# A change to a kernel

A Trainium2 kernel in raw Bass. Each change is traced through the code before it is run; then its result is given, and at the end why.

## The inputs

From the reference program:

~~~python
D_MODEL = 1024
BATCH = 1
SEQ = 256
DEPTH = 1
CHUNK = 64
RWKV_HEAD_DIM = 64
RWKV_WIDTH = D_MODEL
RWKV_HEADS = RWKV_WIDTH // RWKV_HEAD_DIM
CONV_WIDTH = D_MODEL
CONV_KERNEL = 31
DECAY_LORA = D_MODEL // 16
A_LORA = D_MODEL // 16
V_LORA = D_MODEL // 32
G_LORA = D_MODEL // 8
D_FF = -(-8 * D_MODEL // (3 * 256)) * 256
N_IN_COLS = 3 * RWKV_WIDTH + 2 * CONV_WIDTH + 2 * D_MODEL
RMS_EPS = 1e-6
LN_EPS = 1e-5
GN_EPS = 64e-5
DEPTH_2 = 2
N_MIXERS = 2
N_SSD = (DEPTH_2 + 1) // 2
N_FOX = DEPTH_2 // 2
EPS = 1e-6
SSD_EXPAND = 2
SSD_D_INNER = SSD_EXPAND * D_MODEL
SSD_HEAD_DIM = 64
SSD_HEADS = SSD_D_INNER // SSD_HEAD_DIM
SSD_GROUPS = 4
SSD_HPG = SSD_HEADS // SSD_GROUPS
SSD_STATE = 128
SSD_CONV = 4
SSD_CHUNK = 128
SSD_CONV_DIM = SSD_D_INNER + 2 * SSD_GROUPS * SSD_STATE
SSD_IN_DIM = SSD_D_INNER + SSD_CONV_DIM + SSD_HEADS
FOX_HEAD_DIM = 64
FOX_HEADS = D_MODEL // FOX_HEAD_DIM
FOX_D = FOX_HEADS * FOX_HEAD_DIM
FOX_IN_DIM = 4 * FOX_D + FOX_HEADS
def setup_inputs(seed=0):
    out = dict(first_inputs(seed))
    for name, value in second_inputs(seed + 1).items():
        if name != "x":
            out[name + "_2"] = value
    return out
def setup_inputs(seed=0):
    import zlib
    import numpy as np
    out = dict(_drawn_inputs(seed))
    spreads = {}
    factors = {'decay_w1': 4.08,
     'decay_w2': 4.126,
     'k_k': 2.744,
     'gn_b': 8.0,
     'conv_b': 4.208,
     'conv_ln_b': 8.0,
     'mix_norm_g_2': 6.533,
     'ffn_norm_g_2': 8.0,
     'ssd_conv_b_2': 7.052,
     'ssd_d_2': 145.309,
     'ssd_norm_g_2': 8.0,
     'fox_b_f_2': 12.407,
     'fox_q_norm_g_2': 88.845,
     'fox_k_norm_g_2': 34.262,
     'ffn_conv_b_2': 8.0,
     'final_norm_g_2': 22.673}
    for name, (base, spread) in spreads.items():
        noise = np.random.default_rng([zlib.crc32(name.encode()), seed]).standard_normal(out[name].shape)
        drawn = base * np.exp(spread * noise) if base else spread * noise
        out[name] = __import__('jax').numpy.asarray(drawn.astype(out[name].dtype))
    for name, factor in factors.items():
        out[name] = (out[name] * factor).astype(out[name].dtype)
    return out
~~~

## The kernel

This version passes the check below. Parts that the changes do not touch are left out, as marked.

~~~python
from contextlib import ExitStack
import concourse.bass as bass
from concourse import mybir
F32 = mybir.dt.float32
F32R = mybir.dt.float32r
ALU = mybir.AluOpType
ACT = mybir.ActivationFunctionType
AX_X = mybir.AxisListType.X
P = 128
T = 256
D = 1024
KC = D // P
FF = 2816
FC = FF // P
UNIT_COLS = 512
M_PER_UNIT = UNIT_COLS // P
LOOKAHEAD = 3
EXP_MINUS_HALF = 0.6065306597126334
RMS_EPS, LN_EPS, GN_EPS = 1e-6, 1e-5, 64e-5
# ... lines 20 to 22 left out
CONV_TAPS = 31
SSD_INNER, SSD_HEADS, SSD_GROUPS, SSD_TAPS = 2048, 32, 4, 4
SSD_Z, SSD_XBC = SSD_INNER // P, (SSD_INNER + 2 * SSD_GROUPS * P) // P
FOX_HEADS = 16
# ... lines 27 to 34 stand in the diff
        g = u % self.k_split
        return sum(self.nkc[:g])
def params_of(a):
    out = []
# ... lines 39 to 45 stand in the diff
        n = flat.shape[0] // P
        out.append((name, n, flat.rearrange("(n p) -> n p", p=P)))
    return out
def build(nc, a, out):
    ctx = ExitStack()
    with ctx:
        sems = {}
        def sem(name):
            if name not in sems:
                sems[name] = ctx.enter_context(nc.semaphore(name))
            return sems[name]
        def sb(name, shape, dt=F32):
            return ctx.enter_context(nc.sbuf_tensor(name, shape, dt))
        raw = [sb(f"raw{i}", [P, KC, UNIT_COLS]) for i in range(2)]
        w_hi = [sb(f"w_hi{i}", [P, KC, P], F32R) for i in range(M_PER_UNIT)]
        w_lo = [sb(f"w_lo{i}", [P, KC, P], F32R) for i in range(M_PER_UNIT)]
        x_res = sb("x_res", [P, KC, T])
        x_hi_base = nc.sbuf_base
        x_hi = sb("x_hi", [P, KC, T], F32R)
        x_lo = sb("x_lo", [P, KC, T], F32R)
        sub_base = nc.sbuf_base
        sub = sb("sub", [P, 12, T])
        arena_base = nc.sbuf_base
        pj = sb("pj", [P, 96, T])
# ... lines 70 to 78 left out
        rstd = sb("rstd", [P, T])
# ... lines 80 to 139 left out
        act_hi = nc.alloc_sbuf_tensor_at("act_hi", [P, FC, T], F32R, offset=arena_base)
        act_lo = nc.alloc_sbuf_tensor_at("act_lo", [P, FC, T], F32R, offset=arena_base + FC * T * 4)
# ... lines 142 to 171 left out
        key_bias = [pj[:, 40:48, :].rearrange("p a b -> p (a b)").rearrange("p (h k) -> p h k", k=P),
                    pj[:, 80:96, :]]
        v_tok = pj[:, 48:56, :].rearrange("p a b -> p (a b)").rearrange("p (c f) -> p c f", c=2)
        NS, FOX_UNITS, O_GROUP = 4, 16, 4
        sc = [pj[:, 56 + 2 * i:58 + 2 * i, :] for i in range(NS)]
        pt = [pj[:, 64 + 2 * i:66 + 2 * i, :].rearrange("p a b -> p (a b)") for i in range(NS)]
        fox_stat = pj[:, 72, :].rearrange("p (s h) -> p s h", h=2 * FOX_UNITS)
        fox_w = pj[:, 73, 0:KC * FOX_HEADS].rearrange("p (k n) -> p k n", n=FOX_HEADS)
        def fox_unit(i):
            q, r = divmod(i, O_GROUP)
# ... lines 182 to 188 stand in the diff
            v = uv[c % 2][CHUNK:2 * CHUNK, :].rearrange("p (m r h v) -> p r m h v", m=2, r=4, h=2)
            return v[:, r].rearrange("p m h v -> p m (h v)")
        def u_out(r):
            return pb[4][quarter[r], 0:T].rearrange("p (m n) -> p m n", m=2)
        acs_dram = nc.dram_tensor("acs_dram", [3, SSD_HEADS, P], F32, kind="Internal").ap()
        sub_in = nc.dram_tensor("sub_in", [CHUNK, P, CHUNK], F32, kind="Internal").ap()
        cum_dram = nc.dram_tensor("cum_dram", [FOX_HEADS, T], F32, kind="Internal").ap()
        HALF = UNIT_COLS // 2
        halves = (slice(0, HALF), slice(HALF, UNIT_COLS))
        def cols(ap, first):
            v = ap.rearrange("(k p) n -> p k n", p=P)
            return lambda u: [(c, v[:, :, bass.ds(first + UNIT_COLS * u + c.start, HALF)]) for c in halves]
        def gate_up(g, up):
            parts = [w.rearrange("(k p) n -> p k n", p=P) for w in (g, up)]
            return lambda u: [(c, v[:, :, bass.ds(HALF * u, HALF)]) for c, v in zip(halves, parts)]
        def k_split(ap, nkc, parts):
            v = ap.rearrange("(k p) n -> p k n", p=P)
            def source(u):
# ... lines 207 to 212 stand in the diff
        up2, down2 = a["ffn_w_up_2"], a["ffn_w_down_2"]
        L = {}
        order = []
        def layer(name, sources, nkc, **kw):
            L[name] = Layer(name, sources, nkc, **kw)
            order.append(L[name])
        def lora_in(u):
            return [(slice(0, 64), a["decay_w1"][0].rearrange("(k p) n -> p k n", p=P)),
# ... lines 221 to 231 left out
        layer("down0", k_split(a["ffn_w_down"][0], down_kc, 3), down_kc * 2, k_split=3)
        layer("ssd_z", cols(a["ssd_w_in_2"][0], 0), [KC] * 4)
        layer("ssd_xbc", cols(a["ssd_w_in_2"][0], SSD_INNER), [KC] * 6)
        layer("ssd_out", k_split(a["ssd_w_out_2"][0], [8, 8], 2), [8, 8] * 2, k_split=2)
        layer("up1", gate_up(up2[0][:, 0:FF], up2[0][:, FF:2 * FF]), [KC] * 11)
        layer("down1", k_split(down2[0], down_kc, 3), down_kc * 2, k_split=3)
        layer("fox_qk", cols(a["fox_w_in_2"][0], 0), [KC] * 4)
        layer("fox_v", cols(a["fox_w_in_2"][0], 2 * D), [KC] * 2)
# ... lines 240 to 246 stand in the diff
        for ly in order:
            ly.u0, ly.item0, ly.evac0 = unit, item, evac
            ly.landed, ly.free = ([], []), ([], [])
            for u in range(len(ly)):
                s = unit % 2
# ... lines 252 to 258 stand in the diff
                if u % ly.k_split == ly.k_split - 1:
                    evac += M_PER_UNIT
            ly.item1, ly.evac1 = item, evac
        def units(eng, ly, body, lead=0):
            n = len(ly)
            pairs = (n - lead - 2) // 2 if n >= 6 and ly.k_split == 1 else 0
# ... lines 265 to 274 left out
        BANKS = M_PER_UNIT
# ... lines 276 to 280 left out
        def pe_layer(pe, ly, hi, lo, in_ready, in_base, hook=None, after_two=None, halfway=None, high_first=False):
            def body(u, p, last):
                part = u % ly.k_split if isinstance(u, int) else 0
                k0, nk = (ly.first_k(u), ly.nkc[u]) if isinstance(u, int) else (0, KC)
# ... lines 285 to 287 left out
                if halfway and isinstance(u, int) and u == 0:
# ... lines 289 to 291 left out
                    for k in range(nk):
# ... lines 293 to 295 left out
                        for m in range(done):
                            if k == 0:
                                pe.wait_ge(sem("w_lo_ready"), ly.item0 + m + 1)
# ... lines 299 to 301 left out
                            mm = pe.matmul(o, w_lo[m][:, k, :], hi[:, k, :], start=False, stop=k == nk - 1)
                            if k == nk - 1:
                                mm.then_inc(sem("block_done"), 1)
                if high_first and isinstance(u, int) and u == 0:
                    done = LOOKAHEAD
                    for m in range(done):
                        pe.wait_ge(sem("evac_done"), ly.evac0 + m + 1)
                        pe.wait_ge(sem("w_lo_ready"), ly.item0 + m + 1)
# ... lines 310 to 314 left out
                    for m in range(done):
                        for k in range(nk):
                            if m == 0:
                                pe.wait_ge(sem(in_ready), in_base + k + 1)
                            mm = pe.matmul(pb[m][:, 0:T], w_hi[m][:, k, :], lo[:, k, :], start=False, stop=k == nk - 1)
                        mm.then_inc(sem("block_done"), 1)
                    after_two()
                for m in range(done, M_PER_UNIT):
                    pe.wait_ge(sem("w_lo_ready"), ly.item0 + M_PER_UNIT * u + m + 1)
                    if first:
                        pe.wait_ge(sem("evac_done"), ly.evac0 + M_PER_UNIT * group + m + 1)
                    for k in range(nk):
                        if isinstance(u, int) and u < ly.k_split and m == 0:
                            pe.wait_ge(sem(in_ready), in_base + k0 + k + 1)
                        o = pb[m][:, 0:T]
                        pe.matmul(o, w_hi[m][:, k, :], hi[:, k0 + k, :], start=first and k == 0, stop=False)
                        pe.matmul(o, w_hi[m][:, k, :], lo[:, k0 + k, :], start=False, stop=False)
                        mm = pe.matmul(o, w_lo[m][:, k, :], hi[:, k0 + k, :], start=False, stop=final and k == nk - 1)
                    mm.then_inc(sem("block_done"), 1)
                    if after_two and not done and isinstance(u, int) and (u, m) == (0, 1):
                        after_two()
# ... lines 336 to 341 stand in the diff
            if m % (M_PER_UNIT // 2) == 0:
                half = m // (M_PER_UNIT // 2)
                act.wait_ge(sem(f"landed{s}{half}"), nth(ly, u, p, ly.landed[half]))
# ... lines 345 to 356 stand in the diff
                split(eng, ly, 0, 0, m)
        def split_next(split, eng, ly, nxt, u, p, m, last):
            if m + LOOKAHEAD < M_PER_UNIT:
                split(eng, ly, u, p, m + LOOKAHEAD)
            elif not last:
                split(eng, ly, u + 1, (p + 1) % 2, m + LOOKAHEAD - M_PER_UNIT)
            elif nxt:
                split(eng, nxt, 0, 0, m + LOOKAHEAD - M_PER_UNIT)
        def act_layer(act, ly, hook=None, lead=0, nxt=None, begin=None):
# ... lines 366 to 373 left out
        def dve_layer(dve, ly, out_block, hook=None, rest_last=False, nxt=None, begin=None, lead=0):
            def body(u, p, last):
                for m in range(M_PER_UNIT):
                    at_first = begin and isinstance(u, int) and u + m == 0
                    if not rest_last or at_first:
                        split_next(dve_rest, dve, ly, nxt, u, p, m, last)
                    if at_first:
                        begin()
                    if not isinstance(u, int) or u % ly.k_split == ly.k_split - 1:
                        dve.wait_ge(sem("block_done"), ly.item0 + M_PER_UNIT * u + m + 1 + BANKS)
                        out_block(u // ly.k_split if isinstance(u, int) else u, m)
                    if rest_last and not at_first:
                        split_next(dve_rest, dve, ly, nxt, u, p, m, last)
                    if hook:
                        hook(u, m)
            units(dve, ly, body, 2 if begin else lead)
        def par_col(name, i):
            c = col[name]
            return par[:, c + i:c + i + 1] if isinstance(i, int) else par[:, bass.ds(c + i, 1)]
        def tile(base, i):
            return pj[:, base + i, :]
        class Chain:
            def __init__(self, eng, name):
                self.eng, self.sem, self.n = eng, sem(name), 0
# ... lines 398 to 402 left out
            def link(self, ins):
                self.go(ins)
                self.sync()
        X_BASE = {0: 0, 1: 4 * KC, 2: 5 * KC, 3: 6 * KC, 4: 7 * KC, "fox": 8 * KC, 5: 9 * KC}
        RSTD_NORM, RSTD_BRANCH = (1, 3, 5, 6, 7, 8, 9), (2, 4)
# ... lines 408 to 416 left out
        def load_params(eng, tiles, signal, share=slice(None)):
            for t, p0, m, src in list(param_pieces(tiles))[share]:
                eng.dma_start(par_tok[p0:p0 + m, t, :], src).then_inc(sem(signal), 16)
# ... lines 420 to 426 left out
        def _(sp):
            sp.dma_start(x_tok, a["x"][0].rearrange("(c p) d -> p c d", p=P)).then_inc(sem("x_loaded"), 16)
            load_params(sp, range(1), "par_first", slice(0, PAR_SHARE))
            for ly in order:
                s0 = ly.u0 % 2
                def body(u, p, last):
# ... lines 433 to 439 stand in the diff
                            sp.wait_ge(sem("w_lo_ready"), ly.item0 + M_PER_UNIT * (u - 2) + M_PER_UNIT // 2 * (half + 1))
# ... lines 441 to 453 stand in the diff
                    sp.dma_start(heads_col[0:FOX_HEADS, 2:3], a["fox_b_f_2"][0].rearrange("(h a) -> h a", a=1)).then_inc(sem("small_loaded"), 16)
                    for h in range(2):
                        for i, name in enumerate(("fox_q_norm_g_2", "fox_k_norm_g_2")):
                            sp.dma_start(fox_g[64 * h:64 * h + 64, i:i + 1], a[name][0].rearrange("(d a) -> d a", a=1)).then_inc(sem("small_loaded"), 16)
                        sp.dma_start(d_rows[64 * h:64 * h + 64, :], a["ssd_d_2"][0].rearrange("(a h) -> a h", a=1).broadcast_to([64, SSD_HEADS])).then_inc(sem("small_loaded"), 16)
                if ly is order[0]:
                    for u in range(len(ly)):
                        if u == 2:
                            load_params(sp, range(1, par_tiles), "par_loaded")
                        body(u, u % 2, False)
                    for i, (n, rows) in enumerate((("decay_w2", slice(0, 64)), ("a_2", slice(64, 128)), ("g_2", slice(0, 128)))):
# ... lines 465 to 474 stand in the diff
            go, sync, link = ch.go, ch.sync, ch.link
            link(pool.memset(ident[:, :], 0.0))
            link(pool.affine_select(out=ident[:, :], in_=ident[:, :], compare_op=ALU.not_equal, fill=1.0, base=0,
# ... lines 478 to 502 left out
            def add_squares(n):
                def add(i, j):
                    link(pool.tensor_tensor(sub[:, i:i + 2, :], sub[:, i:i + 2, :], sub[:, j:j + 2, :], ALU.add))
                for i in (0, 4):
                    pool.wait_ge(sem("sq_ready"), KC * n + i + 4)
# ... lines 508 to 534 left out
            def decay_piece(i):
                c, hq = divmod(i, 8)
                src = acs_dram[c].rearrange("(a h) l -> a (h l)", a=1)[:, 4 * P * hq:4 * P * hq + 4 * P]
# ... lines 538 to 548 left out
            for h in range(2):
                src = acs_dram[2].rearrange("(a m t) l -> t a m l", a=1, t=2)[h]
# ... lines 551 to 568 left out
            silu_tiles(L["up2"], 2)
        @block.scalar
        def _(act):
# ... lines 572 to 574 left out
            def log_exp():
                act.preload_act_table_set("natural_log_exp_and_others")
# ... lines 577 to 581 left out
                    act.wait_ge(sem("x_ready"), KC * n + k + 1)
                    act.activation(x_hi[:, k, :], x_res[:, k, :], ACT.Copy, scale=par_col(name, o + k)).then_inc(sem("x_hi_ready"), 1)
                    if n and k:
                        act.activation(sub[:, k - 1, :], x_res[:, k - 1, :], ACT.Square).then_inc(sem("sq_ready"), 1)
# ... lines 586 to 588 left out
                    act.activation(sub[:, k, :], x_res[:, k, :], ACT.Square).then_inc(sem("sq_ready"), 1)
# ... lines 590 to 593 left out
                act.activation(rstd[:, :], rs[:, :], ACT.Exp, scale=-0.5).then_inc(sem("rstd_ready"), 1)
            def norm_root(n, bank=7):
                act.wait_ge(sem("ssq_done"), n + 1)
                inverse_root(bank)
# ... lines 598 to 600 left out
            def mix_keep(i, tiles):
                for k in tiles:
                    first = L["rk"].evac0 + KC * i if i < 2 else L["v"].evac0
                    act.wait_ge(sem("evac_done"), first + k + 1 + BANKS)
                    act.activation(slot((R, K, V)[i])[:, k, :], unmixed[i][:, k, :], ACT.Copy,
                                   scale=keep[:, KC * i + k:KC * i + k + 1]).then_inc(sem("mix_kept"), 1)
# ... lines 607 to 626 left out
            def lora_evac(f, dst, bias):
                for j in range(4):
# ... lines 629 to 631 left out
                    if bias:
                        go(act.activation(slot(dst)[:, 2 * j, :], bank[:, 0:T], ACT.Sigmoid, bias=par_col(bias, 2 * j)))
                        act.activation(slot(dst)[:, 2 * j + 1, :], bank[:, T:2 * T], ACT.Sigmoid,
                                       bias=par_col(bias, 2 * j + 1)).then_inc(sem("lora_ready"), 1)
# ... lines 636 to 640 left out
            def v_stages(u, m):
# ... lines 642 to 652 left out
                if i == 3:
                    sync()
                    act.wait_ge(sem("lora_ready"), 8)
                    for k in range(KC):
                        act.activation(rate_tmp[:, k, :], slot(A)[:, k, :], ACT.Identity, scale=par_col("k_a", k),
                                       bias=keep[:, 3 * KC + k:3 * KC + k + 1]).then_inc(sem("mix_kept"), 1)
# ... lines 659 to 763 left out
            def y_heads(u, m):
                if (u, m) == (0, 1):
                    act.wait_ge(sem("pool_stages"), GN_ROOTED)
                    for k in range(KC):
                        act.activation(slot(R)[:, k, :], slot(R)[:, k, :], ACT.Identity, scale=par_col("gn_w", k),
                                       bias=par_col("gn_b", k)).then_inc(sem("gn_root"), 1)
# ... lines 770 to 782 left out
            def branch_squares(i, first, tiles):
                for k in tiles:
                    act.wait_ge(sem("evac_done"), first + k + 1 + BANKS)
                    act.activation(sub[:, k, :], tile(64 if i else 0, k), ACT.Square).then_inc(sem("osq_ready"), 1)
# ... lines 787 to 798 left out
            def ffn(n, up, down, nxt=None, down_hook=None):
                src = g_tile if n == 0 else c_tile
                def sig(u, m):
                    if n == 0:
                        act.wait_ge(sem("evac_done"), up.evac0 + M_PER_UNIT * u + m + 1 + BANKS)
                    else:
                        act.wait_ge(sem("glu_gate"), FC * (n - 1) + 2 * u + m + 1)
                    act.activation(s_tile[m], src[m], ACT.Silu).then_inc(sem("glu_silu_raw"), 1)
                def head(u, m):
                    act.wait_ge(sem("evac_done"), up.evac0 + M_PER_UNIT * u + m + 3 + BANKS)
                    j = 2 * u + m
                    o = act_hi[:, j, :] if isinstance(u, int) else act_hi[:, bass.ds(j, 1), :].rearrange("p a b -> p (a b)")
                    act.activation(o, a_tile[m], ACT.Copy).then_inc(sem("act_hi_ready"), 1)
                def hook(u, m):
                    if m == 1:
                        sig(u, 0)
                        sig(u, 1)
# ... lines 816 to 823 stand in the diff
                    branch_squares(1, first, [m])
                if u == len(L["down0"]) - 1 and m >= 2:
                    branch_squares(1, first, [M_PER_UNIT + m - 2])
            ffn(0, L["up0"], L["down0"], L["ssd_z"], down0_hook)
            post_norm(1, L["down0"].evac0, 7)
            norm_in(2)
            def z_sigmoids(u):
                act.wait_ge(sem("evac_done"), L["ssd_z"].evac0 + M_PER_UNIT * (u + 1) + BANKS)
# ... lines 832 to 838 left out
            def xbc_hook(u, m):
# ... lines 840 to 842 left out
                act.wait_ge(sem("evac_done"), L["ssd_xbc"].evac0 + j + 1 + BANKS)
                act.activation(tile_of(j), conv_in[m], ACT.Identity, scale=par_col("ssd_conv_w_2", (SSD_TAPS - 1) * SSD_XBC + j),
                               bias=par_col("ssd_conv_b_2", j)).then_inc(sem("xbc_begun"), 1)
# ... lines 846 to 849 left out
            def step_sizes():
                log_exp()
                act.wait_ge(sem("small_loaded"), 16 * 12)
# ... lines 853 to 855 left out
                act.activation(dt_e, dt_e, ACT.Ln, bias=1.0).then_inc(sem("log_ready"), 1)
# ... lines 857 to 953 left out
            def gate_sigmoid(g):
                act.wait_ge(sem("evac_done"), L["fox_g"].evac0 + BANKS + O_GROUP * (g + 1))
                t = gate_t[:, O_GROUP * g:O_GROUP * (g + 1), :]
                act.activation(t, t, ACT.Sigmoid).then_inc(sem("fox_gate"), 1)
            for i in range(FOX_UNITS + 2):
                if i < FOX_UNITS:
# ... lines 960 to 962 left out
                    for h in range(2):
                        x = c + 2 * h
                        ins = act.activation(sc[s][:, h, 0:n], sc[s][:, h, 0:n], ACT.Exp, bias=fox_stat[:, 0, x:x + 1],
                                             accum_out=fox_stat[:, 1, x:x + 1])
# ... lines 967 to 970 left out
                if i >= 2:
# ... lines 972 to 976 left out
                    act.activation(pt[s][:, 0:n], pb[2 + j % 2][:, 0:n], ACT.Copy).then_inc(sem("pt_ready"), 1)
# ... lines 978 to 982 left out
                    gate_sigmoid(1)
            for k in range(KC):
                o_head(k)
# ... lines 986 to 998 stand in the diff
            go, sync, link = ch.go, ch.sync, ch.link
            stt, tt, ts = dve.scalar_tensor_tensor, dve.tensor_tensor, dve.tensor_scalar
            def norm_rest(n):
                name, o = NORMS[n]
                for k in range(KC):
                    dve.wait_ge(sem("x_hi_ready"), X_BASE[n] + k + 1)
                    stt(x_lo[:, k, :], x_res[:, k, :], par_col(name, o + k), x_hi[:, k, :].bitcast(F32),
                        ALU.mult, ALU.subtract).then_inc(sem("x_lo_ready"), 1)
            def norm_scale(n):
                dve.wait_ge(sem("rstd_ready"), RSTD_NORM[n])
            def scaled(dst):
                def out_block(u, m):
                    j = M_PER_UNIT * u + m
                    o = dst(j) if isinstance(u, int) else pj[:, bass.ds(j + dst(None), 1), :].rearrange("p a b -> p (a b)")
                    tt(o, pb[m][:, 0:T], rstd[:, :], ALU.mult).then_inc(sem("evac_done"), 1)
# ... lines 1014 to 1016 left out
            for k in range(KC):
                dve.wait_ge(sem("x_turned"), k // 2 + 1)
                dve.tensor_copy(x_res[:, k, :], pb[3 + k // 2][:, T * (k % 2):T * (k % 2) + T]).then_inc(sem("x_ready"), 1)
# ... lines 1020 to 1032 left out
            ts(keep[:, 0:3 * KC], par[:, col["mu_rkv"]:col["mu_rkv"] + 3 * KC], -1.0, 1.0, ALU.mult, ALU.add).then_inc(sem("lora_steps"), 1)
# ... lines 1034 to 1115 left out
            def lower_parts():
                sync()
                for c in range(NCHUNK):
                    dve.wait_ge(sem("lab_done"), c + 1)
                    dst = lab_t[:, 16 * c:16 * c + 16, :].rearrange("s (m h) t -> s h m t", h=2)
# ... lines 1121 to 1166 left out
                    dve.wait_ge(sem("block_done"), L["z"].item0 + j + 1 + BANKS)
# ... lines 1168 to 1251 left out
                    tt(lo[:, k, :], slot(src)[:, k, :], hi[:, k, :].bitcast(F32), ALU.subtract).then_inc(sem("x_lo_ready"), 1)
# ... lines 1253 to 1296 left out
            def plain(dst):
                def out_block(u, m):
                    dve.tensor_copy(tile(dst, M_PER_UNIT * u + m), pb[m][:, 0:T]).then_inc(sem("evac_done"), 1)
                return out_block
            def post_norm(i, src, name):
                dve.wait_ge(sem("rstd_ready"), RSTD_BRANCH[i])
                n = ch.n
                for k in range(KC + 1):
                    if k < KC:
                        go(stt(tile(src, k), tile(src, k), par_col(name, k), rstd[:, :], ALU.mult, ALU.mult))
                    if k:
                        dve.wait_ge(sem("dve_chain"), n + k)
                        tt(x_res[:, k - 1, :], x_res[:, k - 1, :], tile(src, k - 1), ALU.add).then_inc(sem("x_ready"), 1)
# ... lines 1310 to 1312 left out
            def ffn(n, up, down, out_block, nxt=None):
                w = lambda tap, j: par_col("ffn_conv_w_2", (n - 1) * GLU_TAPS * FC + tap * FC + j)
                def hidden(u, m):
                    if m < 2:
                        tt(g_tile[m], pb[m][:, 0:T], rstd[:, :], ALU.mult).then_inc(sem("evac_done"), 1)
                        if n and m == 1:
                            glu_conv(u)
                    else:
                        dve.wait_ge(sem("glu_silu"), FC * n + 2 * u + m - 1)
                        tt(a_tile[m - 2], pb[m][:, 0:T], s_tile[m - 2], ALU.mult).then_inc(sem("evac_done"), 1)
                    if m == 3:
                        for i in range(2):
                            j = 2 * u + i
                            if isinstance(u, int):
                                hi_, lo_ = act_hi[:, j, :], act_lo[:, j, :]
                            else:
                                hi_, lo_ = (t[:, bass.ds(j, 1), :].rearrange("p a b -> p (a b)") for t in (act_hi, act_lo))
                            dve.wait_ge(sem("act_hi_ready"), FC * n + j + 1)
                            tt(lo_, a_tile[i], hi_.bitcast(F32), ALU.subtract).then_inc(sem("act_lo_ready"), 1)
                def glu_conv(u):
                    for s in range(GLU_TAPS):
                        for m in range(2):
                            j = 2 * u + m
                            if s == 0:
                                dve.wait_ge(sem("evac_done"), up.evac0 + M_PER_UNIT * u + m + 1 + BANKS)
                                ins = ts(c_tile[m], g_tile[m], w(2, j), par_col("ffn_conv_b_2", (n - 1) * FC + j), ALU.mult, ALU.add)
                            else:
                                dve.wait_ge(sem("glu_step"), 4 * (len(up) * (n - 1) + u) + 2 * s + m - 1)
# ... lines 1341 to 1347 stand in the diff
                ins.then_inc(sem("x_ready"), 1)
                dve.nop().then_inc(sem("evac_done"), 1)
            ffn(0, L["up0"], L["down0"], plain(64), L["ssd_z"])
            post_norm(1, 64, "post_ffn_norm")
            norm_rest(2)
            def gain_in(n):
                name, o = NORMS[n]
                for k in range(KC):
                    ts(x_gain[:, k, :], x_res[:, k, :], par_col(name, o + k), None, ALU.mult).then_inc(sem("gain_ready"), 1)
# ... lines 1357 to 1366 left out
            def xbc_block(u, m):
                dve.wait_ge(sem("xbc_conv"), M_PER_UNIT * u + m + 1)
                tt(conv_in[m], pb[m][:, 0:T], rstd[:, :], ALU.mult).then_inc(sem("evac_done"), 1)
# ... lines 1370 to 1387 left out
                dve.wait_ge(sem("small_loaded"), 16 * 12)
# ... lines 1389 to 1435 left out
            for i in range(17):
# ... lines 1437 to 1449 left out
                if i >= 1:
                    c, hq = divmod(i - 1, 8)
                    dve.wait_ge(sem("y_done"), i)
                    src = pb[2 + (i - 1) % 2][:, 0:T].rearrange("p (m l) -> p m l", l=P)
# ... lines 1454 to 1519 left out
                tt(x_lo[:, k, :], o_fox[:, k, :], x_hi[:, k, :].bitcast(F32), ALU.subtract).then_inc(sem("x_lo_ready"), 1)
# ... lines 1521 to 1540 left out
            for i in range(FOX_UNITS + 6):
                if i < FOX_UNITS:
# ... lines 1543 to 1549 left out
                    tt(sc[s][:, :, 0:n], pb[i % 2][:, 0:2 * n].rearrange("p (h k) -> p h k", k=n),
                       key_bias[qc][:, heads[0]:heads[1] + 1:2, 0:n], ALU.add).then_inc(sem("masked"), 1)
                if i == 0:
                    v_rows(1)
                if i % 2 and i < FOX_UNITS:
                    j = i // 2
                    dve.wait_ge(sem("block_done"), L["fox_g"].item0 + j + 1 + BANKS)
                    tt(gate_t[:, j, :], pb[5][:, 0:T], rstd[:, :], ALU.mult).then_inc(sem("evac_done"), 1)
# ... lines 1558 to 1565 left out
                    o_gate((i - 9) // O_GROUP)
                if FOX_UNITS <= i < FOX_UNITS + O_GROUP:
                    o_rest(i - FOX_UNITS)
            for k in range(O_GROUP, KC):
# ... lines 1570 to 1584 stand in the diff
            def sum_squares(n, bank=7):
                pe.wait_ge(sem("sq_added"), n + 1)
                mm(pb[bank][:, 0:T], ones[:, :], sub[:, 0, :], start=True, stop=True).then_inc(sem("ssq_done"), 1)
            def sum_tiles(n, bank=7):
                for k in range(KC):
                    pe.wait_ge(sem("sq_ready"), KC * n + k + 1)
                    ins = mm(pb[bank][:, 0:T], ones[:, :], sub[:, k, :], start=k == 0, stop=k == KC - 1)
                ins.then_inc(sem("ssq_done"), 1)
# ... lines 1593 to 1600 left out
            def turn(o, i):
                n = i.shape[0]
                return pe.transpose(o, i, ident[0:n, 0:n])
            for i in range(BANKS):
                pe.nop().then_inc(sem("block_done"), 1)
            pe.wait_ge(sem("const_ready"), 1)
            pe.wait_ge(sem("x_loaded"), 16)
            for k in range(KC):
                for c in range(2):
                    ins = turn(pb[3 + k // 2][:, T * (k % 2) + P * c:T * (k % 2) + P * c + P], x_tok[:, c, P * k:P * k + P])
                if k % 2:
                    ins.then_inc(sem("x_turned"), 1)
            pe.wait_ge(sem("par_first"), 16 * n_pieces(range(1)))
            turn(pb[1][:, 0:P], par_tok[:, 0, :]).then_inc(sem("par_turned"), 1)
# ... lines 1615 to 1626 left out
            def lora_products(f):
                rows, src, mid = lora_rows[f]
                if f == 0:
                    pe.wait_ge(sem("small_loaded"), 16 * 3)
# ... lines 1631 to 1671 left out
                    pe.wait_ge(sem("w_lo_ready"), ly.item0 + j + 1)
# ... lines 1673 to 1678 left out
                    ins.then_inc(sem("block_done"), 1)
# ... lines 1680 to 1891 left out
                    pe.wait_ge(sem("small_loaded"), 16 * 13)
# ... lines 1893 to 1923 left out
            for i in range(FOX_UNITS + 3):
# ... lines 1925 to 1937 left out
                if i % 2 == 0 and i < FOX_UNITS:
                    j = i // 2
                    pe.wait_ge(sem("w_lo_ready"), gates.item0 + j + 1)
                    pe.wait_ge(sem("evac_done"), gates.evac0 + BANKS + j)
# ... lines 1942 to 1946 left out
                    ins.then_inc(sem("block_done"), 1)
# ... lines 1948 to 1957 left out
                if i >= 3:
# ... lines 1959 to 1967 left out
                    for h in range(2):
                        f = HEAD * heads[h]
                        o = HEAD * (heads[h] % (2 * O_GROUP))
                        for b in range(nb):
                            ins = mm(pb[4 + 3 * (q % 2)][:, o:o + HEAD],
                                     pt[s][:, P * (nb * h + b):P * (nb * h + b) + P], v_tok[:, b, f:f + HEAD], start=b == 0, stop=b == nb - 1)
                    ins.then_inc(sem("pv_done"), 1)
# ... lines 1975 to 1989 stand in the diff
    from concourse import mybir as _mybir
    from concourse.bass_utils import run_bass_kernel_spmd as _run
    nc = _bacc.Bacc("TRN2", target_bir_lowering=False, num_devices=1)
    arrays, args = {}, {}
# ... lines 1994 to 2003 left out
~~~

## The check

Each version is built for the chip and then run in the instruction-level simulator with its race detector on. The run must end, and the outputs must be finite and agree with the reference within bounds. A version can fail by a data race, a semaphore race, a deadlock, NaN or inf, wrong values, a read of memory that it has not written, or a refusal by the build. The simulator fills memory that was never written with NaN and refuses most reads of bytes that still belong to an earlier tile.

## Change 1, to the kernel above

~~~diff
--- before.py
+++ after.py
@@ -27,8 +27,8 @@
 GLU_TAPS = 3
 MASKED = -1e30
 class Layer:
-    def __init__(self, name, sources, nkc, k_split=1, dmas=(1, 1)):
-        self.name, self.sources, self.nkc, self.k_split, self.dmas = name, sources, nkc, k_split, dmas
+    def __init__(self, name, sources, nkc, k_split=1, dmas=(1, 1), by_k=False):
+        self.name, self.sources, self.nkc, self.k_split, self.dmas, self.by_k = name, sources, nkc, k_split, dmas, by_k
     def __len__(self):
         return len(self.nkc)
     def first_k(self, u):
@@ -39,7 +39,7 @@
     for name in ("pre_mix_norm", "post_mix_norm", "pre_ffn_norm", "post_ffn_norm", "mu_rkv", "mu_wag", "decay_w0",
                  "a_0", "k_k", "k_a", "r_k", "gn_w", "gn_b", "conv_dw", "conv_b", "conv_ln_w", "conv_ln_b",
                  "mix_norm_g_2", "ffn_norm_g_2", "ssd_conv_w_2", "ssd_conv_b_2", "ssd_norm_g_2",
-                 "ffn_conv_w_2", "ffn_conv_b_2", "final_norm_g_2"):
+                 "ffn_conv_w_2", "ffn_conv_b_2"):
         ap = a[name]
         names = " ".join(f"d{i}" for i in range(len(ap.shape)))
         flat = ap.rearrange(f"{names} -> ({names})")
@@ -182,7 +182,11 @@
             first = 2 * O_GROUP * (q // 2) + 4 * (r // 2) + r % 2
             return q % 2, (first, first + 2), 2 * O_GROUP * q + first % (2 * O_GROUP)
         pj4 = pj[:, :, :].rearrange("p (s k) t -> p s k t", k=KC)
-        y_tok = pj[:, 0:8, :].rearrange("p a b -> p (a b)").rearrange("p (c d) -> p c d", c=2)
+        x_last = pj[:, 48:56, :].rearrange("p a b -> p (a b)").rearrange("p (c d) -> p c d", c=2)
+        gain_last = pj[:, 56:60, :].rearrange("p a b -> p (a b)")
+        y_tok = pj[:, 60:68, :].rearrange("p a b -> p (a b)").rearrange("p (c d) -> p c d", c=2)
+        sq_last = sub[:, 10:12, :].rearrange("p a b -> p (a b)")
+        stat_last = pj[:, 68, 0:8].rearrange("p (s c) -> p s c", c=2)
         cum_neg = dt_z
         pb = [ctx.enter_context(nc.psum_tensor(f"pb{i}", [P, 512], F32)) for i in range(8)]
         def u_rows(c, r):
@@ -207,6 +211,13 @@
                 k0 = sum(nkc[:u % parts])
                 n0 = UNIT_COLS * (u // parts)
                 return [(c, v[:, k0:k0 + nkc[u % parts], n0 + c.start:n0 + c.stop]) for c in halves]
+            return source
+        def k_halves(ap, nkc, parts):
+            v = ap.rearrange("(k p) n -> p k n", p=P)
+            def source(u):
+                k0, nk = sum(nkc[:u % parts]), nkc[u % parts]
+                n0 = UNIT_COLS * (u // parts)
+                return [(k, v[:, k0 + k.start:k0 + k.stop, n0:n0 + UNIT_COLS]) for k in (slice(0, KC // 2), slice(KC // 2, nk))]
             return source
         w_in = a["w_in"][0]
         down_kc = [8, 7, 7]
@@ -240,7 +251,7 @@
         layer("fox_g", cols(a["fox_w_in_2"][0], 3 * D), [KC] * 2)
         layer("fox_out", cols(a["fox_w_out_2"][0], 0), [KC] * 2)
         layer("up2", gate_up(up2[1][:, 0:FF], up2[1][:, FF:2 * FF]), [KC] * 11)
-        layer("down2", k_split(down2[1], down_kc, 3), down_kc * 2, k_split=3)
+        layer("down2", k_halves(down2[1], down_kc, 3), down_kc * 2, k_split=3, by_k=True)
         landed = [[0, 0], [0, 0]]
         unit, item, evac = 0, 0, 0
         occupant = [[None, None], [None, None]]
@@ -252,7 +263,7 @@
                 for half in range(2):
                     landed[s][half] += 16 * ly.dmas[half]
                     ly.landed[half].append(landed[s][half])
-                    ly.free[half].append(occupant[s][half])
+                    ly.free[half].append(occupant[s][1 if ly.by_k and u < 2 else half])
                     occupant[s][half] = ("w_lo_ready", item + M_PER_UNIT // 2 * (half + 1))
                 unit += 1
                 item += M_PER_UNIT
@@ -336,6 +347,14 @@
                     if hook:
                         hook(u, m)
             units(pe, ly, body, lead=2)
+        def piece(ly, w, nk, m):
+            if not ly.by_k:
+                return w[:, 0:nk, :]
+            return w[:, :, :].rearrange("p k n -> p (k n)").rearrange("p (k n) -> p k n", n=UNIT_COLS)[:, 0:min(2, nk - 2 * m), :]
+        def raw_piece(ly, s, nk, m):
+            if not ly.by_k:
+                return raw[s][:, 0:nk, m * P:(m + 1) * P]
+            return raw[s][:, 2 * m:min(2 * m + 2, nk), :]
         def act_head(act, ly, u, p, m):
             s = (ly.u0 + p) % 2
             nk = ly.nkc[u] if isinstance(u, int) else KC
@@ -345,12 +364,12 @@
             if ly.name == "lora_in" and m == 2:
                 act.wait_ge(sem("lora_steps"), 5)
             act.wait_ge(sem("block_done"), ly.item0 + M_PER_UNIT * u + m + 1)
-            act.activation(w_hi[m][:, 0:nk, :], raw[s][:, 0:nk, m * P:(m + 1) * P], ACT.Copy).then_inc(sem("w_hi_ready"), 1)
+            act.activation(piece(ly, w_hi[m], nk, m), raw_piece(ly, s, nk, m), ACT.Copy).then_inc(sem("w_hi_ready"), 1)
         def dve_rest(dve, ly, u, p, m):
             s = (ly.u0 + p) % 2
             nk = ly.nkc[u] if isinstance(u, int) else KC
             dve.wait_ge(sem("w_hi_ready"), ly.item0 + M_PER_UNIT * u + m + 1)
-            dve.tensor_tensor(w_lo[m][:, 0:nk, :], raw[s][:, 0:nk, m * P:(m + 1) * P], w_hi[m][:, 0:nk, :].bitcast(F32),
+            dve.tensor_tensor(piece(ly, w_lo[m], nk, m), raw_piece(ly, s, nk, m), piece(ly, w_hi[m], nk, m).bitcast(F32),
                               ALU.subtract).then_inc(sem("w_lo_ready"), 1)
         def ahead(split, eng, ly):
             for m in range(LOOKAHEAD):
@@ -433,7 +452,7 @@
                     s = (ly.u0 + p) % 2
                     nk = ly.nkc[u] if isinstance(u, int) else KC
                     for half in range(2):
-                        parts = [x for x in ly.sources(u) if x[0].start // HALF == half]
+                        parts = ly.sources(u)[half:half + 1] if ly.by_k else [x for x in ly.sources(u) if x[0].start // HALF == half]
                         if not parts:
                             continue
                         if not isinstance(u, int):
@@ -441,13 +460,16 @@
                         elif ly.free[half][u]:
                             sp.wait_ge(sem(ly.free[half][u][0]), ly.free[half][u][1])
                         for c, src in parts:
-                            sp.dma_start(raw[s][:, 0:nk, c], src).then_inc(sem(f"landed{s}{half}"), 16)
+                            dst = raw[s][:, c, :] if ly.by_k else raw[s][:, 0:nk, c]
+                            sp.dma_start(dst, src).then_inc(sem(f"landed{s}{half}"), 16)
                 if ly.name == "down0":
                     sp.wait_ge(sem("w_lo_ready"), L["up0"].item1)
                     sp.dma_start(dt_w, a["ssd_w_in_2"][0].rearrange("(k p) n -> p k n", p=P)[:, :, 5120:5120 + SSD_HEADS]).then_inc(sem("dt_w_loaded"), 16)
                 if ly.name == "down1":
                     sp.wait_ge(sem("w_lo_ready"), L["up1"].item1)
                     sp.dma_start(fox_w, a["fox_w_in_2"][0].rearrange("(k p) n -> p k n", p=P)[:, :, 4 * D:4 * D + FOX_HEADS]).then_inc(sem("small_loaded"), 16)
+                if ly.name == "down2":
+                    sp.dma_start(gain_last, a["final_norm_g_2"].rearrange("(a d) -> a d", a=1).broadcast_to([P, D])).then_inc(sem("small_loaded"), 16)
                 if ly.name == "conv_out":
                     for i, name in enumerate(("ssd_dt_bias_2", "ssd_a_log_2")):
                         sp.dma_start(heads_col[:, i:i + 1], a[name][0].rearrange("(h a) -> h a", a=1)).then_inc(sem("small_loaded"), 16)
@@ -465,10 +487,12 @@
                         sp.dma_start(w2[rows, D * i:D * i + D], a[n][0]).then_inc(sem("small_loaded"), 16)
                 else:
                     units(sp, ly, body)
-            for c in range(2):
-                sp.wait_ge(sem("y_tok_ready"), 2 * (c + 1))
-                sp.dma_start(out[0, c * P:(c + 1) * P, :], y_tok[:, c, :]).then_inc(sem("out_done"), 16)
-            sp.wait_ge(sem("out_done"), 32)
+            for i in range(4):
+                c, b = divmod(i, 2)
+                half = slice(UNIT_COLS * b, UNIT_COLS * b + UNIT_COLS)
+                sp.wait_ge(sem(f"y_tok_ready{b}"), c + 1)
+                sp.dma_start(out[0, c * P:(c + 1) * P, half], y_tok[:, c, half]).then_inc(sem("out_done"), 16)
+            sp.wait_ge(sem("out_done"), 64)
         @block.gpsimd
         def _(pool):
             ch = Chain(pool, "pool_chain")
@@ -816,8 +840,27 @@
                     if m == 3:
                         head(u, 0)
                         head(u, 1)
+                    if n == 2 and isinstance(u, int) and (u, m) == (8, 2):
+                        residual_rows()
                 act_layer(act, up, hook, nxt=down, begin=lambda: norm_root((1, 3, 5)[n]))
                 act_layer(act, down, down_hook, nxt=nxt)
+            def residual_rows():
+                for i in range(4):
+                    act.wait_ge(sem("x_turned"), 4 + i + 1)
+                    act.activation(x_last[:, i // 2, UNIT_COLS * (i % 2):UNIT_COLS * (i % 2) + UNIT_COLS], pb[4 + i][:, :], ACT.Copy).then_inc(sem("res_ready"), 1)
+            def row_squares(b, c):
+                act.wait_ge(sem("x_ready"), 6 * KC + 2 * b + c + 1)
+                if b == 1:
+                    act.wait_ge(sem("sq_ready"), 6 * KC + 2)
+                act.activation(sq_last, x_last[:, c, UNIT_COLS * b:UNIT_COLS * b + UNIT_COLS], ACT.Square,
+                               accum_out=stat_last[:, b, c:c + 1]).then_inc(sem("sq_ready"), 1)
+            def down2_hook(u, m):
+                if (u, m) == (0, 3):
+                    log_exp()
+                if (u, m) == (3, 2):
+                    row_squares(0, 0)
+                    act.wait_ge(sem("sq_ready"), 6 * KC + 1)
+                    row_squares(0, 1)
             def down0_hook(u, m):
                 first = L["down0"].evac0
                 if u == L["down0"].k_split:
@@ -986,13 +1029,19 @@
             act_layer(act, L["fox_out"], nxt=L["up2"])
             act.wait_ge(sem("block_done"), L["fox_out"].item1 + BANKS)
             norm_in(5)
-            ffn(2, L["up2"], L["down2"])
-            for k in range(KC):
-                if k == 0:
-                    log_exp()
-                act.wait_ge(sem("x_ready"), KC * 6 + k + 1)
-                act.activation(sub[:, k, :], x_res[:, k, :], ACT.Square).then_inc(sem("sq_ready"), 1)
-            norm_root(6)
+            ffn(2, L["up2"], L["down2"], down_hook=down2_hook)
+            for c in range(2):
+                if c:
+                    act.wait_ge(sem("sq_ready"), 6 * KC + 3)
+                row_squares(1, c)
+                act.wait_ge(sem("row_bias"), 1)
+                act.wait_ge(sem("sq_ready"), 6 * KC + 3 + c)
+                link(act.activation(stat_last[:, 3, c:c + 1], stat_last[:, 1, c:c + 1], ACT.Ln, scale=1.0 / D, bias=stat_last[:, 2, c:c + 1]))
+                act.activation(stat_last[:, 3, c:c + 1], stat_last[:, 3, c:c + 1], ACT.Exp, scale=-0.5).then_inc(sem("rstd_ready"), 1)
+                act.wait_ge(sem("rstd_ready"), RSTD_NORM[5] + c + 1)
+                act.wait_ge(sem("row_gained"), 3 + c)
+                y = y_tok[:, c, UNIT_COLS:D]
+                act.activation(y, y, ACT.Copy, scale=stat_last[:, 3, c:c + 1]).then_inc(sem("y_tok_ready1"), 1)
         @block.vector
         def _(dve):
             ch = Chain(dve, "dve_chain")
@@ -1341,7 +1390,8 @@
                                 ins = stt(c_tile[m][:, s:T], g_tile[m][:, 0:T - s], w(2 - s, j), c_tile[m][:, s:T], ALU.mult, ALU.add)
                             ins.then_inc(sem("glu_gate" if s == GLU_TAPS - 1 else "glu_step"), 1)
                 dve_layer(dve, up, hidden, rest_last=True, nxt=down, begin=lambda: norm_scale((1, 3, 5)[n]))
-                dve_layer(dve, down, out_block, nxt=nxt)
+                if not down.by_k:
+                    dve_layer(dve, down, out_block, nxt=nxt)
             def residual(u, m):
                 x = x_res[:, M_PER_UNIT * u + m, :]
                 ins = tt(x, x, pb[m][:, 0:T], ALU.add)
@@ -1570,15 +1620,42 @@
                 o_rest(k)
             dve_layer(dve, L["fox_out"], residual, nxt=L["up2"])
             norm_rest(5)
-            ffn(2, L["up2"], L["down2"], residual)
-            dve.wait_ge(sem("x_ready"), KC * 7)
-            norm_scale(6)
-            for k in range(KC):
-                stt(tile(16, k), x_res[:, k, :], par_col("final_norm_g_2", k), rstd[:, :], ALU.mult, ALU.mult).then_inc(sem("y_ready"), 1)
-            for i in range(4):
-                c, b = divmod(i, 2)
-                dve.wait_ge(sem("x_turned"), 4 + i + 1)
-                dve.tensor_copy(y_tok[:, c, 512 * b:512 * b + 512], pb[3 + i][:, :]).then_inc(sem("y_tok_ready"), 1)
+            ffn(2, L["up2"], L["down2"], None)
+            def gain_rows(b, c):
+                half = slice(UNIT_COLS * b, UNIT_COLS * b + UNIT_COLS)
+                dve.wait_ge(sem("x_ready"), 6 * KC + 2 * b + c + 1)
+                tt(y_tok[:, c, half], x_last[:, c, half], gain_last[:, half], ALU.mult).then_inc(sem("row_gained"), 1)
+            def add_rows(b, c):
+                t = x_last[:, c, UNIT_COLS * b:UNIT_COLS * b + UNIT_COLS]
+                tt(t, t, pb[4 + 2 * b + c][:, :], ALU.add).then_inc(sem("x_ready"), 1)
+            ly = L["down2"]
+            n_units = len(ly)
+            for u in range(n_units):
+                for m in range(M_PER_UNIT):
+                    split_next(dve_rest, dve, ly, None, u, u % 2, m, u == n_units - 1)
+                    if (u, m) == (ly.k_split - 1, M_PER_UNIT - 1):
+                        dve.wait_ge(sem("res_ready"), 4)
+                        dve.wait_ge(sem("block_done"), ly.item0 + M_PER_UNIT * ly.k_split + BANKS)
+                        for c in range(2):
+                            add_rows(0, c)
+                    if (u, m) == (ly.k_split, 1):
+                        dve.wait_ge(sem("small_loaded"), 16 * 14)
+                        for c in range(2):
+                            gain_rows(0, c)
+                    if (u, m) == (ly.k_split + 1, 1):
+                        dve.wait_ge(sem("sq_ready"), 6 * KC + 2)
+                        ts(stat_last[:, 2, :], stat_last[:, 0, :], 1.0 / D, RMS_EPS, ALU.mult, ALU.add).then_inc(sem("row_bias"), 1)
+            dve.wait_ge(sem("rows_done"), 1)
+            add_rows(1, 0)
+            gain_rows(1, 0)
+            dve.wait_ge(sem("block_done"), ly.item1 + BANKS)
+            add_rows(1, 1)
+            gain_rows(1, 1)
+            for c in range(2):
+                dve.wait_ge(sem("rstd_ready"), RSTD_NORM[5] + c + 1)
+                dve.wait_ge(sem("row_gained"), 2)
+                y = y_tok[:, c, 0:UNIT_COLS]
+                ts(y, y, stat_last[:, 3, c:c + 1], None, ALU.mult).then_inc(sem("y_tok_ready0"), 1)
         @block.tensor
         def _(pe):
             mm = pe.matmul
@@ -1975,15 +2052,40 @@
                 if i >= 8 and (i - 8) % O_GROUP == 0:
                     o_turns((i - 8) // O_GROUP)
             pe_layer(pe, L["fox_out"], x_hi, x_lo, "x_lo_ready", X_BASE["fox"], halfway=lambda: o_turns(3))
-            pe_layer(pe, L["up2"], x_hi, x_lo, "x_lo_ready", X_BASE[5], after_two=lambda: sum_squares(5), high_first=True)
-            pe_layer(pe, L["down2"], act_hi, act_lo, "act_lo_ready", FC * 2)
-            sum_tiles(6)
-            for i in range(4):
-                c, b = divmod(i, 2)
-                pe.wait_ge(sem("y_ready"), 4 * b + 4)
-                for r in range(4):
-                    ins = turn(pb[3 + i][:, P * r:P * r + P], tile(16, 4 * b + r)[:, P * c:P * c + P])
-                ins.then_inc(sem("x_turned"), 1)
+            def residual_turns(u, m):
+                if not (isinstance(u, int) and (u, m) == (8, 0)):
+                    return
+                pe.wait_ge(sem("rstd_ready"), RSTD_NORM[5])
+                for i in range(4):
+                    c, b = divmod(i, 2)
+                    for r in range(4):
+                        ins = turn(pb[4 + i][:, P * r:P * r + P], x_res[:, 4 * b + r, P * c:P * c + P])
+                    ins.then_inc(sem("x_turned"), 1)
+            pe_layer(pe, L["up2"], x_hi, x_lo, "x_lo_ready", X_BASE[5], residual_turns, after_two=lambda: sum_squares(5), high_first=True)
+            ly = L["down2"]
+            pe.wait_ge(sem("res_ready"), 4)
+            def row_products(u, sides):
+                n, part = divmod(u, ly.k_split)
+                k0, nk = ly.first_k(u), ly.nkc[u]
+                for m in range(M_PER_UNIT):
+                    pe.wait_ge(sem("w_lo_ready"), ly.item0 + M_PER_UNIT * u + m + 1)
+                    for k in range(2 * m, min(2 * m + 2, nk)):
+                        if n == 0:
+                            pe.wait_ge(sem("act_lo_ready"), FC * 2 + k0 + k + 1)
+                        hi, lo = (piece(ly, w[m], nk, m)[:, k - 2 * m, :] for w in (w_hi, w_lo))
+                        for c in sides:
+                            t, o = slice(P * c, P * c + P), pb[4 + 2 * n + c][:, :]
+                            mm(o, act_hi[:, k0 + k, t], hi, start=part == 0 and k == 0, stop=False)
+                            mm(o, act_hi[:, k0 + k, t], lo, start=False, stop=False)
+                            ins = mm(o, act_lo[:, k0 + k, t], hi, start=False, stop=part == ly.k_split - 1 and k == nk - 1)
+                    if 1 in sides:
+                        ins.then_inc(sem("block_done"), 1)
+                if 1 not in sides:
+                    ins.then_inc(sem("rows_done"), 1)
+            for u in range(len(ly) - 1):
+                row_products(u, (0, 1))
+            row_products(len(ly) - 1, (0,))
+            row_products(len(ly) - 1, (1,))
 def kernel(**inputs):
     import numpy as _np
     import concourse.bacc as _bacc
~~~

### Trace

1. Hunks in order.
 - `Layer` gains `by_k`.
 - `final_norm_g_2` leaves `params_of`.
 - New views: `x_last` pj 48..55, `gain_last` 56..59, `y_tok` 60..67, `stat_last` 68, `sq_last` in sub 10..11.
 - `k_halves` halves a unit by k, not by column; `down2` uses it; the `free` table changes for `by_k`.
 - `piece`/`raw_piece` reshape w_hi/w_lo/raw; `act_head` and `dve_rest` use them.
 - SP: raw destination by k, a gain DMA on `small_loaded`, four output DMAs.
 - ACT: `residual_rows`, `row_squares`, `down2_hook`, and a new tail.
 - DVE: its own `down2` loop and tail.
 - PE: `residual_turns` into pb4..7, `row_products`, and `rows_done`.

2. Parameter columns. Do fewer columns change the tile count? Taking shapes from the constants, the list holds 752 columns instead of 760, and both need 6 tiles of 128. The removed name was last, so no other column moves. Its printed use, `par_col("final_norm_g_2", k)`, is removed too.

3. Weight pieces. `w_hi[m]` has 8*128 = 1024 words, viewed as 2 rows of 512. With nk=8, m=0..3 take raw k 0-1, 2-3, 4-5, 6-7. With nk=7, m=3 gives `min(2, 1)` = 1 row, and `raw[s][:, 6:7, :]` matches it. DMA half 0 brings k 0..3 and half 1 brings 4..nk-1. `act_head` waits for half 0 at m=0 and half 1 at m=2, so each piece is covered. Each half is one DMA of +16, which agrees with `dmas=(1, 1)`.

4. Raw reuse. The first two down2 units overwrite raw laid out by column, where every k row spans all four up2 items. `occupant[s][1 if ly.by_k and u < 2 else half]` makes both halves wait for item+4. At half=1 only `occupant[s][0]` has been updated, so the old entry is still read. From u=2 the old half 0 is items 0,1, which are exactly k 0..3. This order holds.

5. Split hand-over. DVE's up2 layer, with `nxt=down`, issues down2 items 0..2. The new loop issues (u, 3) at m=0, then (u+1, 0..2) with the other slot parity, and nothing past unit 5. The unit loop for ACT has k_split=3, so pairs=0 and every u is an int. PE increments `block_done` once per (u, m), with the last unit's increments only in side 1. That keeps 24 increments, and w_hi[m] is not overwritten before both sides have used it.

6. Residual turns. For PE, n=11 and lead=2 give pairs=3: units 2..7 loop and 8..10 are unrolled, so (8, 0) is an int. For ACT, lead 2 gives the same and lead 0 puts 0..7 in the loop, so (8, 2) is an int either way. up2 writes pb0..3, plus pb7 for the squares. PE waits `rstd_ready` >= RSTD_NORM[5] = 8, after the read of pb7. x_res is final then, and no remaining line writes it. The first turns left `x_turned` at 4, so ACT's 5..8 are right. pb[4+i] goes to token block i//2, half i%2, matching the transpose operands. PE's turns wait on nothing from ACT's (8, 2), so no cycle forms.

7. Could the turned data be overwritten early? PE waits `res_ready` >= 4 before the first down2 matmul with start=True on pb4. Banks: column half 0 uses 4 and 5, half 1 uses 6 and 7. `add_rows(0, c)` reads 4 and 5 while PE may run on 6 and 7. At the end DVE reads pb6 after `rows_done` while PE writes pb7: different banks, so no collision of the kind the Trainium skill's PSUM page describes.

8. Matmul shape: stationary act_hi [128 features, 128 tokens], moving [128, 512], output [128, 512] fp32, exactly one bank. The page "TensorE: Matmul & The Clock Gate" allows 512 moving columns. Start is true only at part 0, k 0 for each c; later parts accumulate. Bank order `4 + 2 * n + c` equals DVE's `4 + 2 * b + c`. `act_lo_ready` >= 44+k0+k+1 covers each tile in n=0, and act_lo follows act_hi.

9. Semaphore totals. x_ready: initial 8 plus five residual rounds gives 48. add_rows makes 49 (0,0), 50 (0,1), 51 (1,0), 52 (1,1), which fits 48+2b+c+1. sq_ready starts the tail at 48; squares bring 49, 50, 51, 52, and the waits 49, 50, 51 and 51+c agree. row_gained runs 1..4; ACT wants 3+c and DVE 2. rstd_ready goes 9, 10. small_loaded: 3 + 9 at conv_out = 12, fox_w 13, gain 14; the wait is 16*14 and only gain is then in flight.

10. Deadlock trial. DVE at (2, 3) waits for block_done through unit 2. It has already issued w_lo up to (3, 2), so PE can finish unit 2. ACT at (3, 2) waits x_ready 49, given by DVE at (2, 3), whose needs reach only w_hi (3, 2), issued by ACT in unit 2. DVE at (4, 1) waits sq_ready 50, and ACT's squares depend on nothing later. In the tail, ACT c=0 needs row_gained 3, which DVE issues before it waits for rstd 9. No cycle.

11. Values. `stat_last[:, 2]` = sumsq0/D + eps; Ln takes sumsq1/D plus that bias; Exp at -0.5 gives the rstd. `log_exp` is loaded at down2 (0, 3), after up2's last Silu. Squares into sq_last are separated by sq_ready waits, and Ln to Exp by `link`. ACT's own binding of `link` sits in left-out lines 572-574; ACT's printed `go` and `sync` show that a chain exists there.

12. Bytes under new names. act_hi is pj 0..21 and act_lo is 22..43, clear of 48 and up. The old tenants v_tok, sc and pt are finished before up2. The gain DMA follows SP's waits on w_lo_ready deep in up2, ordering it after sc[0], sc[1]. The places of g_tile, s_tile, a_tile and c_tile are in lines left out, so whether x_last or the gain meets them during up2 is not visible. y_tok is first written in down2 unit 3.

13. Output. SP waits `y_tok_ready{b}` >= c+1; each semaphore has one producer, in c order. Four DMAs give 64. The scales in place follow the gain products through row_gained.

14. Weighing: no printed line shows a fault. The riskiest new access is ACT's write of x_last while up2 still runs, with the pb4..7 reuse beside it, closed by PE's `pe.wait_ge(sem("res_ready"), 4)` and DVE's `dve.wait_ge(sem("res_ready"), 4)`. The unseen placement of the up-layer tiles is the remaining doubt. The forecast is a pass.

Verdict before the run: it passes the check (chance of passing: 82 in 100).

### Result

The version passed the check. It also gave the right result on a Trainium2 chip.

## Why change 1 passed

A near version failed with a data race:

~~~text
RaceCondition: Single-core race (core 0)
WRITE(raw0) without proper synchronization with prior op READ(raw0) which is Activation instruction #1160, but this WRITE is only synchronized with Activation instructions through #1155. The current op is SDMA packets on HWDGE queue of SP (qSPDynamicHW) engines 0,1,2,3,4,5,6,7,8,9,10,11,12,13,14,15 (#218 on engine 0).
Prior Instruction I-3292 : ACT Activation wait:S[block_done]>=355 out=[dt.float32r@w_hi2_set:[[1024, 128], [1, 1024]]] in=[dt.float32@raw0_set+256:[[4096, 128], [512, 8], [1, 128]], 0, 1, 0] func=ActivationFunctionType.Copy  update:S[w_hi_ready]++1
[cut]
~~~

From that version to this one:

~~~diff
--- before.py
+++ after.py
@@ -264,5 +264,5 @@
                     landed[s][half] += 16 * ly.dmas[half]
                     ly.landed[half].append(landed[s][half])
-                    ly.free[half].append(occupant[s][half])
+                    ly.free[half].append(occupant[s][1 if ly.by_k and u < 2 else half])
                     occupant[s][half] = ("w_lo_ready", item + M_PER_UNIT // 2 * (half + 1))
                 unit += 1
~~~

The likeliest break was the change of raw layout from `up2` to `down2`. An `up2` item m reads `raw[s][:, 0:nk, m * P:(m + 1) * P]`, so every k row serves all four items. A `down2` half DMA writes `raw[s][:, c, :]`: half 0 is k 0 to 3 across all 512 columns, and so touches the columns of items 2 and 3 too.

The near version recorded `occupant[s][half]`. For half 0 that is `w_lo_ready` at item+2, which covers items 0 and 1 only. Its message fits: the unprotected ACT read writes `w_hi2` and reads `raw0` from offset 256, 8 rows of stride 512 by 128, which is item 2 in column layout. The DMA is synchronized only through Activation #1155, the read is #1160. The message names only `raw0`; that the write is half 0 of one of the first two `down2` units follows from the diff, whose one line changes the wait of that half alone.

`occupant[s][1 if ly.by_k and u < 2 else half]` makes both halves wait for item+4. `dve_rest` waits on `w_hi_ready` before it increments `w_lo_ready`, so that count covers the ACT and DVE reads alike. Two units suffice, one per slot; from u=2 items 0 and 1 are exactly k 0 to 3. The rule, that a write must be ordered after earlier reads of the same bytes, comes from the message; the extents come from the code.

The trace in hindsight. Step 4 decided it: it saw that every k row spans all four `up2` items, that both halves wait for item+4, and that the entry for half 1 is not yet overwritten when half 1 reads it. The near run confirms that hazard. Step 14 named a different access as riskiest, the `x_last` write and the reuse of pb4 to pb7, so the ranking missed the place that the near version broke.

Steps 11 and 12 rested on left-out lines: ACT's `link`, and the places of `g_tile`, `s_tile`, `a_tile` and `c_tile`. The simulator's pass settles both for that run, and the chip's right result is separate evidence.

To carry over. When a buffer's DMA halves change axis from columns to k rows, check for the first unit in each slot that each half waits for every old reader of its new extent, not for the readers of the like-numbered old half.
